# A change to a kernel

A Trainium2 kernel in raw Bass. Each change is traced through the code before it is run; then its result is given, and at the end why.

## The inputs

From the reference program:

~~~python
D_MODEL = 1024
BATCH = 1
SEQ = 512
DEPTH = 1
CHUNK = 64
D_MIX = D_MODEL
N_GROUPS = 4
GROUP_W = D_MIX // N_GROUPS
HEAD_DIM = 64
FOX_HEADS = GROUP_W // HEAD_DIM
FOX_DH = HEAD_DIM
Q_BLOCK = 128
FOX_BIAS_INIT = 2.0
GDN_HEADS = GROUP_W // HEAD_DIM
GDN_DK = HEAD_DIM
GDN_DV = HEAD_DIM
GDN_CONV = 4
HG_HEADS = GROUP_W // HEAD_DIM
HG_DK = HEAD_DIM
HG_DV = HEAD_DIM
HG_KW = HG_HEADS * HG_DK
GLA_HEADS = GROUP_W // HEAD_DIM
GLA_DV = HEAD_DIM
GLA_DK = HEAD_DIM // 2
GLA_KW = GLA_HEADS * GLA_DK
GLA_RANK = 16
GLA_NORM = 16.0
LA_BLOCK = 16
D_FF = ((8 * D_MODEL // 3 + 255) // 256) * 256
FFN_CONV = 3
EPS = 1e-6
IN_SIZES = (
    3 * GROUP_W, FOX_HEADS,
    3 * GROUP_W, GDN_HEADS, GDN_HEADS, GROUP_W,
    HG_KW, HG_KW, GROUP_W, GROUP_W,
    2 * GLA_KW, GROUP_W, GLA_RANK, GROUP_W,
)
IN_COLS = sum(IN_SIZES)
DEPTH_2 = 2
N_CONV_LAYERS = DEPTH_2 // 2
N_MLA_LAYERS = DEPTH_2 - N_CONV_LAYERS
CONV_WIDTH = 3
V_HEAD_DIM = 128
N_HEADS = D_MODEL // V_HEAD_DIM
def setup_inputs(seed=0):
    out = dict(first_inputs(seed))
    for name, value in second_inputs(seed + 1).items():
        if name != "x":
            out[name + "_2"] = value
    return out
def setup_inputs(seed=0):
    import zlib
    import numpy as np
    out = dict(_drawn_inputs(seed))
    spreads = {}
    factors = {'fox_b_f': 17.342,
     'gla_b_gk': 4.251,
     'ffn_conv_b': 3.886,
     'conv_norm_g_2': 4.487,
     'conv_ffn_norm_g_2': 27.13,
     'kv_norm_g_2': 40.593,
     'kv_latent_norm_g_2': 47.072,
     'mla_norm_g_2': 41.852,
     'mla_q_norm_g_2': 41.572,
     'mla_ffn_norm_g_2': 39.276,
     'final_norm_g_2': 7.994}
    for name, (base, spread) in spreads.items():
        noise = np.random.default_rng([zlib.crc32(name.encode()), seed]).standard_normal(out[name].shape)
        drawn = base * np.exp(spread * noise) if base else spread * noise
        out[name] = jnp.asarray(drawn.astype(out[name].dtype))
    for name, factor in factors.items():
        out[name] = (out[name] * factor).astype(out[name].dtype)
    return out
~~~

## The kernel

This version passes the check below. Parts that the changes do not touch are left out, as marked.

~~~python
import numpy as np
import concourse.bass as bass
from concourse import mybir
from contextlib import ExitStack
F32 = mybir.dt.float32
F32R = mybir.dt.float32r
I32 = mybir.dt.int32
ALU = mybir.AluOpType
ACT = mybir.ActivationFunctionType
AX = mybir.AxisListType
P = 128
T = 512
D = 1024
KT = D // P
TT = T // P
DH = 64
FF = 2816
FT = FF // P
THIRDS = ((0, 8), (8, 7), (15, 7))
GC = 64
# ... lines 21 to 26 left out
UNIT = KT * P
RAW = 4
PARTS = 2
_LEVELS = [1, 2, 4, 8, 16, 32]
_COLS = {}
def _lay():
    at = 0
# ... lines 34 to 48 left out
        at, n = _COLS[name]
# ... lines 50 to 92 left out
FIRST = {}
# ... lines 94 to 120 left out
        for part in range(3):
# ... lines 122 to 129 left out
    for part in range(2):
# ... lines 131 to 140 left out
LOADED = []
# ... lines 142 to 145 left out
class Steps:
    def __init__(self, sems, known):
        self.sems, self.known = sems, known
        self.count = dict.fromkeys(sems, 0)
        self.at, self.banks, self.ring, self.last = {}, {}, 0, {}
    def step(self, engine, name):
        assert name not in self.at, name
        self.count[engine] += 1
        self.at[name] = (engine, self.count[engine])
        return self.sems[engine], 1
    def after(self, name):
        if self.known is None:
            return self.sems["dve"], 1
        engine, value = self.known.at[name]
        return self.sems[engine], value
# ... lines 161 to 164 left out
        before = self.last.get(b)
        self.last[b] = key
        return b, before
    def bank(self, key):
        return self.known.banks[key] if self.known else 0
TILE0, NORM0, PAIR0, GATED0, XPART0 = {}, {}, {}, {}, {}
_tiles = _pairs = _gates = 0
for _s in ["w_out", "ffn1_up", "ffn1_down", "conv_in", "conv_out", "ffn2_up", "ffn2_down", "w_o", "ffn3_up", "ffn3_down"]:
    TILE0[_s] = _tiles
    if _s == "conv_in" or _s.endswith("_up"):
        _n = KT if _s == "conv_in" else FT
        PAIR0[_s], GATED0[_s] = _pairs, _gates
        _tiles += (3 if _s == "conv_in" else 2) * _n
        _pairs += _n
        _gates += 0 if _s == "conv_in" else _n
    else:
        NORM0[_s] = KT * len(NORM0)
        _tiles += KT
# ... lines 183 to 188 stand in the diff
    with ctx:
        def sb(name, shape, dt=F32, c=ctx):
            return c.enter_context(nc.sbuf_tensor(name, shape, dt))
        def sem(name):
            return ctx.enter_context(nc.semaphore(name))
        xT = sb("xT", [P, KT, T])
        xhi = sb("xhi", [P, KT, T], F32R)
        xlo = sb("xlo", [P, KT, T], F32R)
        raw = sb("raw", [P, RAW, UNIT])
        whi = sb("whi", [P, PARTS, UNIT], F32R)
        wlo = sb("wlo", [P, PARTS, UNIT], F32R)
# ... lines 200 to 202 left out
        sq = sb("sq", [P, 2, T])
        ssq = sb("ssq", [P, T])
        rs = sb("rs", [P, T])
        xg = sb("xg", [P, 2, T])
        stat = sb("stat", [P, 4, 4])
        credit = sb("credit", [P, 112])
        ps = ctx.enter_context(nc.psum_tensor("ps", [P, 8, T], F32))
        NRING = 6
        def acc(tile):
            return ps[:, tile % 2, :]
        def ring(b):
            return ps[:, 2 + b, :]
        def C(name):
            at, n = _COLS[name]
            return cst[:, at:at + n]
        def par(name, k=0):
            return pcol[:, _ROWS[name][0] + k:_ROWS[name][0] + k + 1]
        def tile_of(buf, m):
            return buf[:, bass.ds(m, 1), :].rearrange("p o t -> p (o t)")
        S = Steps({e: sem(f"{e}_steps") for e in ("pe", "act", "dve", "pool")}, known)
        step, after = S.step, S.after
        unit_loaded = [sem(f"unit_loaded{i}") for i in range(RAW)]
        hi_split, lo_split, unit_used = sem("hi_split"), sem("lo_split"), sem("unit_used")
        acc_free = sem("acc_free")
        x_hi, x_lo, squared, summed = sem("x_hi"), sem("x_lo"), sem("squared"), sem("summed")
# ... lines 228 to 233 stand in the diff
        pos_loaded, stored = sem("pos_loaded"), sem("stored")
        v, a, g, t_ = nc.vector, nc.scalar, nc.gpsimd, nc.tensor
        def f32(ap):
            return ap.bitcast(F32)
        def pe_ring(pe, key):
            b, before = S.take_bank(key, NRING)
            if before is not None:
                pe.wait_ge(*after(f"{before} taken"))
            return ring(b)
        def full(eng, key):
            eng.wait_ge(*after(f"{key} full"))
            return ring(S.bank(key))
        def unit_view(buf, u):
            _, kt, n, _ = UNITS[u]
            return buf[:, u % (RAW if buf is raw else PARTS), 0:kt * n].rearrange("p (k c) -> p k c", c=n)
        def is_past(u, i, per):
            return u + (per * i if isinstance(i, int) else 0) >= len(UNITS)
        def in_loop(value, i, per):
            return value if i is None else value + per * i
        def load_unit(sp, u):
            name, kt, n, pieces = UNITS[u]
            if u >= RAW:
                sp.wait_ge(lo_split, u - RAW + 1)
            at = 0
            for r0, c0, m in pieces:
                dst = unit_view(raw, u)[:, :, at:at + m]
                src = A[name][r0:r0 + kt * P, c0:c0 + m].rearrange("(k p) c -> p k c", p=P)
                sp.dma_start(dst, src).then_inc(unit_loaded[u % RAW], 16)
                at += m
        def load_loop(sp, stage, n_units, per, col):
            with sp.Fori(0, n_units // per) as i:
                for j in range(per):
# ... lines 266 to 268 left out
                    sp.wait_ge(lo_split, u - RAW + 1 + per * i)
                    src = A[name][r0:r0 + kt * P, bass.ds(col(i, j), n)].rearrange("(k p) c -> p k c", p=P)
                    sp.dma_start(unit_view(raw, u), src).then_inc(unit_loaded[u % RAW], 16)
        def elements(u, i, per):
            units = [UNITS[u]] + ([UNITS[u + per]] if i is not None and u + per < len(UNITS) else [])
            return max(kt * n for _, kt, n, _ in units)
        def split_hi(act, u, i=None, per=0):
            if is_past(u, i, per):
                return
            n = elements(u, i, per)
            act.wait_ge(unit_loaded[u % RAW], in_loop(LOADED[u], i, 16 * per // RAW))
            if u >= PARTS:
                act.wait_ge(unit_used, in_loop(u - PARTS + 1, i, per))
            a.activation(whi[:, u % PARTS, 0:n], raw[:, u % RAW, 0:n], ACT.Copy).then_inc(hi_split, 1)
        def split_lo(dve, u, i=None, per=0, e=v):
            if is_past(u, i, per):
                return
            n = elements(u, i, per)
            dve.wait_ge(hi_split, in_loop(u + 1, i, per))
            e.tensor_tensor(wlo[:, u % PARTS, 0:n], raw[:, u % RAW, 0:n], f32(whi[:, u % PARTS, 0:n]),
                            ALU.subtract).then_inc(lo_split, 1)
        def passes(out, wh, wl, xh, xl, first, last):
            t_.matmul(out, wh, xh, start=first, stop=False)
# ... lines 292 to 305 stand in the diff
            if ks is None or ks[1] == kt:
                last.then_inc(*(step("pe", full) if full else (unit_used, 1)))
        def pe_sum(pe, name, n0):
            out = pe_ring(pe, f"{name} sum")
            pe.wait_ge(summed, n0 + KT + 2)
            t_.matmul(out, C("ones"), ssq[:, :], start=True, stop=True).then_inc(*step("pe", f"{name} sum full"))
        def act_rstd(act, name, width, out, columns=T, table=True):
            key = f"{name} sum"
            if table:
                a.preload_act_table_set("natural_log_exp_and_others")
            bank = full(act, key)[:, 0:columns]
            a.activation(out, bank, ACT.Ln, scale=1.0 / width, bias=C("eps")).then_inc(*step("act", f"{key} taken"))
            act.wait_ge(*after(f"{key} taken"))
            a.activation(out, out, ACT.Exp, scale=-0.5).then_inc(*step("act", f"{name} rstd"))
        def dve_scale(dve, name, tiles, src, gain, hi, lo, rstd, r, before=None, unit=None):
            def low(k):
                dve.wait_ge(*after(f"{name} hi{k}"))
                v.tensor_tensor(lo[:, k, :], xg[:, k % 2, :], f32(hi[:, k, :]),
                                ALU.subtract).then_inc(*step("dve", f"{name} lo{k}"))
            dve.wait_ge(*after(rstd))
            if before:
                dve.wait_ge(*after(before))
            for k in range(tiles):
                if k >= 2:
                    dve.wait_ge(*after(f"{name} lo{k - 2}"))
# ... lines 331 to 343 left out
        def act_gained(act, name, k):
            a.activation(tile_of(xT if name == "final_norm_g_2" else xhi, k), tile_of(xT, k), ACT.Copy,
                         scale=gain_of(name, k)).then_inc(x_hi, 1)
# ... lines 347 to 359 left out
        def parts_of(name):
            return lambda pe, k: pe.wait_ge(x_lo, XPART0[name] + k + 1)
# ... lines 362 to 370 left out
        def pe_residual(pe, stage, thirds, x, ready, order=None):
            per, np_, tiles = round_of(thirds)
            parts = THIRDS if thirds else ((0, KT),)
            n0 = TILE0[stage]
            regained = x[0] is xhi
            def body(i, last, begin=0):
                for j in range(begin, per):
                    m, part = divmod(j, np_)
                    reads = last and j == per - 1
                    if part == 0:
                        pe.wait_ge(acc_free, n0 + m + 1 + tiles * i)
                    product(pe, FIRST[stage] + j, m, i, per, x, parts[part][0], part == 0, part == np_ - 1,
                            ready if m == 0 else None, order=None if reads else order, reads=reads)
            if x[0] is c_hi:
                for m, ks in ((0, (0, KT - 1)), (1, (0, KT // 2)), (0, (KT - 1, KT)), (1, (KT // 2, KT))):
                    if ks[0] == 0:
                        pe.wait_ge(acc_free, n0 + m + 1)
                    product(pe, FIRST[stage] + m, m, x=x, ready=ready if m == 0 else None, ks=ks)
                body(0, False, 2)
            with pe.Fori(x[0] is c_hi, KT // tiles - regained) as i:
                body(i, False)
            if regained:
                body(KT // tiles - 1, True)
        def act_residual(act, stage, thirds, gain, following=None):
            per, np_, tiles = round_of(thirds)
# ... lines 396 to 418 left out
        def dve_residual(dve, stage, thirds, gain, following=None):
# ... lines 420 to 463 left out
        def pe_up(pe, stage, name, gain, residual):
            n0 = TILE0[stage]
            def body(i, first):
                for j in range(4):
                    pe.wait_ge(acc_free, n0 + j + 1 + 4 * i)
                    product(pe, FIRST[stage] + j, j, i, 4, ready=parts_of(gain) if first and j == 0 else None)
                    if first and j == 0:
                        pe_sum(pe, name, NORM0[residual])
            body(0, True)
            with pe.Fori(1, FT // 2) as i:
                body(i, False)
        def act_up(act, stage, conv, h_hi, zS, yg, yu):
            u0, p0, n0 = FIRST[stage], PAIR0[stage], TILE0[stage]
            a.preload_act_table_set("silu_and_others")
            with act.Fori(0, FT // 2) as i:
                for j in range(4):
                    pair, is_up = j // 2, j % 2
                    m = pair + 2 * i
                    split_hi(act, u0 + j + 2, i, 4)
                    if conv:
                        mt = m + FT * is_up
                        act.wait_ge(prod_done, p0 + pair + 1 + 2 * i)
                        act.wait_ge(acc_free, n0 + j + 3 + 4 * i)
                        a.activation((yu if is_up else yg)[:, pair, :], zS[:, is_up, :], ACT.Identity,
                                     scale=ffn_w(2, mt), bias=ffn_b(mt)).then_inc(tap_done, 1)
                        if is_up:
                            act.wait_ge(conv_done, j + 2 + 4 * i)
                            a.activation(yg[:, pair, :], yg[:, pair, :], ACT.Silu).then_inc(gated, 1)
                    elif not is_up:
                        act.wait_ge(acc_free, n0 + j + 3 + 4 * i)
                        a.activation(yg[:, pair, :], zS[:, 0, :], ACT.Silu).then_inc(gated, 1)
                    if is_up:
                        act.wait_ge(prod_done, p0 + pair + 3 + 2 * i)
                        a.activation(tile_of(h_hi, m), xg[:, pair, :], ACT.Copy).then_inc(prod_hi, 1)
        def dve_up(dve, stage, conv, rstd, zS, yg, yu):
            u0, p0, n0 = FIRST[stage], PAIR0[stage], TILE0[stage]
            dve.wait_ge(*after(rstd))
            with dve.Fori(0, FT // 2) as i:
                for j in range(4):
                    pair, is_up = j // 2, j % 2
                    z = zS[:, is_up, :]
                    dve.wait_ge(unit_used, u0 + j + 1 + 4 * i)
                    if conv:
                        dve.wait_ge(conv_done, j + 1 + 4 * i)
                    else:
                        dve.wait_ge(prod_done, p0 + pair + 2 + 2 * i)
                    v.tensor_tensor(z, acc(j), rs[:, :], ALU.mult).then_inc(acc_free, 1)
                    split_lo(dve, u0 + j + 2, i, 4)
                    dve.wait_ge(acc_free, n0 + j + 3 + 4 * i)
                    if conv:
                        y, mt = (yu if is_up else yg)[:, pair, :], pair + 2 * i + FT * is_up
                        dve.wait_ge(tap_done, j + 1 + 4 * i)
                        v.scalar_tensor_tensor(y[:, 1:T], z[:, 0:T - 1], ffn_w(1, mt), y[:, 1:T], ALU.mult,
                                               ALU.add).then_inc(tap2_done, 1)
                        dve.wait_ge(tap2_done, j + 1 + 4 * i)
                        v.scalar_tensor_tensor(y[:, 2:T], z[:, 0:T - 2], ffn_w(0, mt), y[:, 2:T], ALU.mult,
                                               ALU.add).then_inc(conv_done, 1)
                    if is_up:
                        if conv:
                            dve.wait_ge(conv_done, j + 3 + 4 * i)
                        dve.wait_ge(gated, GATED0[stage] + pair + 1 + 2 * i)
# ... lines 525 to 530 stand in the diff
                for m in range(2):
                    pool.wait_ge(prod_hi, p0 + m + 1 + 2 * i)
                    g.tensor_tensor(tile_of(h_lo, m + 2 * i), xg[:, m, :], f32(tile_of(h_hi, m + 2 * i)),
                                    ALU.subtract).then_inc(prod_lo, 1)
        def pe_conv_in(pe):
            n0 = TILE0["conv_in"]
            def body(i, first):
                for j in range(12):
                    pe.wait_ge(acc_free, n0 + j + 1 + 12 * i)
                    product(pe, FIRST["conv_in"] + j, j, i, 12,
                            ready=parts_of("conv_norm_g_2") if first and j == 0 else None)
                    if first and j == 0:
                        pe_sum(pe, "conv norm", NORM0["ffn1_down"])
            body(0, True)
            with pe.Fori(1, KT // 4) as i:
                body(i, False)
        def act_conv_in(act, h_hi, zS, yS):
            u0, p0 = FIRST["conv_in"], PAIR0["conv_in"]
            with act.Fori(0, KT // 4) as i:
                for j in range(12):
                    m, part = divmod(j, 3)
                    split_hi(act, u0 + j + 2, i, 12)
                    if part == 2:
                        act.wait_ge(acc_free, TILE0["conv_in"] + j + 3 + 12 * i)
                        act.wait_ge(prod_done, p0 + m + 1 + 4 * i)
                        a.activation(yS[:, m % 2, :], zS[:, m % 2, :], ACT.Copy,
                                     scale=gain_of("conv_w_2", 2 * KT + m + 4 * i)).then_inc(tap_done, 1)
                        act.wait_ge(prod_done, p0 + m + 3 + 4 * i)
                        a.activation(tile_of(h_hi, m + 4 * i), xg[:, m % 2, :], ACT.Copy).then_inc(prod_hi, 1)
        def dve_conv_in(dve, bS, cS, zS, yS, r2):
            u0, p0, n0 = FIRST["conv_in"], PAIR0["conv_in"], TILE0["conv_in"]
            dve.wait_ge(*after("conv norm rstd"))
            v.tensor_tensor(r2[:, :], rs[:, :], rs[:, :], ALU.mult).then_inc(*step("dve", "conv norm rstd^2"))
            dve.wait_ge(*after("conv norm rstd^2"))
            with dve.Fori(0, KT // 4) as i:
                for j in range(12):
                    m, part = divmod(j, 3)
# ... lines 568 to 580 left out
                    c0 = 2 * FT + 2 * m + 8 * i
# ... lines 582 to 712 left out
        def pe_in(pe, u, ks=None):
# ... lines 714 to 721 left out
        def act_copy_in(act, u, dst, scale=1.0):
# ... lines 723 to 738 left out
        def dve_silu(dve, name, x, scale=1.0):
# ... lines 740 to 744 left out
        def act_head_norm(act, name, src, ready, scale, n=0):
# ... lines 746 to 767 left out
        def dve_head_norm(dve, name, src, gain, which=None):
# ... lines 769 to 894 left out
        HALF_T = T // 2
# ... lines 896 to 1181 left out
        def pe_la(pe, nm, also, unit):
            L = LA[nm]
# ... lines 1184 to 1278 left out
        def dve_la_setup(dve, nm):
            L = LA[nm]
# ... lines 1281 to 1301 left out
        def dve_la(dve, nm, also):
            L = LA[nm]
# ... lines 1304 to 1454 left out
        def attn_pe(pe, tag, heads, logits, values, PT, ready, between=None):
# ... lines 1456 to 1483 left out
        def attn_act(act, tag, heads, PT, each=None, start=None, behind=None):
# ... lines 1485 to 1513 left out
        def attn_dve(dve, tag, heads, each, between=None, behind=None):
# ... lines 1515 to 1559 left out
        def pe_fox(pe):
            def ready(pe, h):
# ... lines 1562 to 1600 left out
        def dve_fox(dve):
# ... lines 1602 to 1610 left out
            def gate(m):
# ... lines 1612 to 1614 left out
            for i in range(2):
                dve.wait_ge(*after(f"fox out rs{i}"))
# ... lines 1617 to 1626 left out
        def act_mix(act, tiles):
            for m in tiles:
                act.wait_ge(*after(f"mix{m}"))
                a.activation(xhi[:, m, :], mixT[:, m, :], ACT.Copy).then_inc(*step("act", f"mix hi{m}"))
        def dve_mix(dve, tiles):
            for m in tiles:
                dve.wait_ge(*after(f"mix hi{m}"))
                v.tensor_tensor(xlo[:, m, :], mixT[:, m, :], f32(xhi[:, m, :]),
                                ALU.subtract).then_inc(*step("dve", f"mix lo{m}"))
        mixers.close()
        ffn = ctx.enter_context(ExitStack())
        h_hi = sb("h_hi", [P, FT, T], F32R, ffn)
# ... lines 1639 to 1644 stand in the diff
        bS, cS, vS, yS = (sb(n, [P, 2, T], F32, conv) for n in ("bS", "cS", "vS", "yS"))
        r2 = sb("r2", [P, T], c=conv)
        conv.close()
        mla = ctx.enter_context(ExitStack())
        kn = sb("kn", [P, NH2, T], c=mla)
# ... lines 1650 to 1654 left out
        latent = ctx.enter_context(ExitStack())
# ... lines 1656 to 1661 left out
        ang, wrap = sb("ang", [P, 2, T], c=latent), sb("wrap", [P, T], c=latent)
        turns = sb("turns", [P, T], I32, latent)
        latent.close()
        attn = ctx.enter_context(ExitStack())
        PB["mla"] = sb("mla_P", [P, 4, T], c=attn)
# ... lines 1667 to 1677 stand in the diff
        for _g in range(2):
            MLA_TILES += [f"qp{2 * _g + p}" for p in range(2)] + [f"qn{4 * _g + h}" for h in range(4)]
        tile_no = {n: i for i, n in enumerate(MLA_TILES)}
        def mla_acc(name):
            return acc(tile_no[name])
# ... lines 1683 to 1685 left out
        def pe_latent_sum(pe, name, n):
            out = pe_ring(pe, f"{name} sum")
# ... lines 1688 to 1691 left out
        def act_latent_square(act, name, x, k, ready):
            act.wait_ge(*after(ready))
            a.activation(squares[name][:, k, :], x[:, k, :], ACT.Square).then_inc(*step("act", f"{name} square{k}"))
        def pe_mla(pe):
# ... lines 1696 to 1712 left out
            for h in range(NH2):
                pe_mla_wait(pe, f"kn{h}")
                product(pe, u + h // 4, tile_no[f"kn{h}"], x=(lhi, llo),
                        ready=(lambda pe, k: pe.wait_ge(*after(f"lat lo{k}"))) if h == 0 else None,
                        cols=P * (h % 4), full=f"kn{h} full" if h % 4 < 3 else None)
                if h == 3:
                    pe_latent_sum(pe, "cq", 3)
            for gr in range(2):
                pe.wait_ge(lo_split, u + 2 + gr + 1)
                wh, wl = (unit_view(b, u + 2 + gr) for b in (whi, wlo))
# ... lines 1723 to 1730 left out
            for gr in range(2):
                for p in range(2):
                    name = f"qp{2 * gr + p}"
                    pe_mla_wait(pe, name)
                    product(pe, u + 3 * gr, tile_no[name], x=(chi, clo), cols=P * p, full=f"{name} full" if p == 0 else None,
                            ready=(lambda pe, k: pe.wait_ge(*after(f"cq lo{k}"))) if name == "qp0" else None)
# ... lines 1737 to 1748 left out
            def ready(pe, h):
# ... lines 1750 to 1912 left out
        HALF = D // 2
# ... lines 1914 to 1939 left out
        def act_final(act):
            act_rstd(act, "final norm", D, final_rstd, TT)
            act.wait_ge(*after("final norm rstd"))
            for half, t in HALVES:
                if t % 2 == 0:
                    a.activation(fin[:, t, half * HALF:(half + 1) * HALF], final_full(act, half, t), ACT.Copy,
                                 scale=stat[:, t, 0:1]).then_inc(*step("act", f"final{half}{t} taken"))
# ... lines 1947 to 1953 left out
        def sp_final(sp):
            for half, t in HALVES:
                sp.wait_ge(*after(f"final{half}{t} taken"))
                cols = slice(half * HALF, (half + 1) * HALF)
# ... lines 1958 to 1963 left out
        def _(sp):
# ... lines 1965 to 1969 left out
            def up(i, j):
# ... lines 1971 to 1989 left out
        def _(pool):
# ... lines 1991 to 2003 left out
            pool_fox(pool)
            pool_load_again(pool)
            pool_residual(pool, "w_out", "mix1")
            pool_products(pool, "ffn1_up", FT, h_hi, h_lo)
# ... lines 2008 to 2018 stand in the diff
            pe_load(pe)
            for u in range(12):
                pe_in(pe, u)
            pe.wait_ge(cst_loaded, 16)
# ... lines 2023 to 2057 left out
            pe_fox(pe)
            pe_residual(pe, "w_out", False, (xhi, xlo), lambda pe, k: pe.wait_ge(*after(f"mix lo{k}")), MIX_ORDER)
            pe_up(pe, "ffn1_up", "norm2", "norm2_g", "w_out")
            def products(stage):
                return lambda pe, k: pe.wait_ge(prod_lo, PAIR0[stage] + k + 3)
# ... lines 2063 to 2074 stand in the diff
            act.dma_start(cst[:, 0:NCONST0], cst_d[:, 0:NCONST0]).then_inc(cst0_loaded, 16)
            load_rows(act)
            act_load(act)
            act.wait_ge(cst_loaded, 16)
            for u in range(9):
# ... lines 2080 to 2086 left out
                split_hi(act, u + 2)
            def unit(u):
                dst = (mx[:, 6, :], mx[:, 7, :], mixT[:, 0, :], mixT[:, 1, :], mixT[:, 6, :], mixT[:, 7, :])[u - 9]
                act_copy_in(act, u, dst, 32 ** -0.5 if u == 9 else 1.0)
                split_hi(act, u + 2)
# ... lines 2092 to 2149 left out
            act_fox(act)
            act_residual(act, "w_out", False, None, "norm2_g")
            act_rstd(act, "norm2", D, rs[:, :])
            act_up(act, "ffn1_up", True, h_hi, zS, yg, yu)
            act_residual(act, "ffn1_down", True, "conv_norm_g_2")
# ... lines 2155 to 2167 stand in the diff
        def _(dve):
            dve_load(dve)
            dve.wait_ge(cst_loaded, 16)
            for u in range(9):
                if u <= 5:
# ... lines 2173 to 2179 left out
                split_lo(dve, u + 2)
            split_lo(dve, 11)
            dve_gates(dve)
            split_lo(dve, 12)
# ... lines 2184 to 2230 left out
            def in_hg1(j):
                if j == 0:
                    split_lo(dve, 28)
                elif j == 1:
                    dve_fox_norm(dve, range(2))
                elif j == 3:
                    dve_fox_norm(dve, range(2, 4))
                    split_lo(dve, 29)
# ... lines 2239 to 2243 left out
            split_lo(dve, 30)
            dve_fox(dve)
            dve_mix(dve, MIX_ORDER[6:])
            dve_residual(dve, "w_out", False, None, "norm2_g")
            dve_up(dve, "ffn1_up", True, "norm2 rstd", zS, yg, yu)
# ... lines 2249 to 2259 stand in the diff
_OUT = (1, T, D)
def _program(nc, arrays, known):
    aps = {n: nc.dram_tensor(f"in_{n}", a.shape, mybir.dt.from_np(a.dtype), kind="ExternalInput").ap()
           for n, a in arrays.items()}
# ... lines 2264 to 2293 left out
~~~

## The check

Each version is built for the chip and then run in the instruction-level simulator with its race detector on. The run must end, and the outputs must be finite and agree with the reference within bounds. A version can fail by a data race, a semaphore race, a deadlock, NaN or inf, wrong values, a read of memory that it has not written, or a refusal by the build. The simulator fills memory that was never written with NaN and refuses most reads of bytes that still belong to an earlier tile.

## Change 1, to the kernel above

~~~diff
--- before.py
+++ after.py
@@ -183,6 +183,11 @@
 for _s in ["norm2_g", "conv_norm_g_2", "conv_ffn_norm_g_2", "kv_norm_g_2", "mla_norm_g_2", "mla_ffn_norm_g_2",
            "final_norm_g_2"]:
     XPART0[_s] = KT * len(XPART0)
+HU, HT = UNIT // 2, T // 2
+SEVEN_END = FT // 2 - 1
+SEVENS = SEVEN_END - 1
+SEVEN0 = {"ffn2_up": 0, "ffn3_up": 1}
+X_SUMS = ("t1", "t2", "t3", "t4")
 XREAD0 = {_s: (KT - 1) * _n for _n, _s in enumerate(["norm2_g", "mla_norm_g_2", "mla_ffn_norm_g_2"])}
 def build(nc, A, cst_d, out_d, known):
     ctx = ExitStack()
@@ -228,6 +233,9 @@
         tap_done, tap2_done, conv_done, gated = sem("tap_done"), sem("tap2_done"), sem("conv_done"), sem("gated")
         prod_done, prod_hi, prod_lo = sem("prod_done"), sem("prod_hi"), sem("prod_lo")
         x_read = sem("x_read")
+        sums_made, sums_hi, sums_lo = sem("sums_made"), sem("sums_hi"), sem("sums_lo")
+        block_done, block_kept, block_added = sem("block_done"), sem("block_kept"), sem("block_added")
+        S.sems["acc_free"] = acc_free
         x_loaded = [sem(f"x_loaded{i}") for i in range(TT)]
         cst0_loaded, cst_loaded = sem("cst0_loaded"), sem("cst_loaded")
         rows_loaded, small_loaded, x_again = sem("rows_loaded"), sem("small_loaded"), sem("x_again")
@@ -292,14 +300,14 @@
             t_.matmul(out, wh, xl, start=False, stop=False)
             return t_.matmul(out, wl, xh, start=False, stop=last)
         def product(pe, u, tile, i=None, per=0, x=(xhi, xlo), k0=0, start=True, stop=True, ready=None, cols=0,
-                    full=None, order=None, ks=None, reads=False):
+                    full=None, order=None, ks=None, reads=False, out=None):
             kt = UNITS[u][1]
             pe.wait_ge(lo_split, in_loop(u + 1, i, per))
             for n, k in list(enumerate(order or range(kt)))[slice(*(ks or (0, kt)))]:
                 if ready is not None:
                     ready(pe, k0 + k)
                 wh, wl = (unit_view(b, u)[:, k, cols:cols + P] for b in (whi, wlo))
-                last = passes(acc(tile), wh, wl, x[0][:, k0 + k, :], x[1][:, k0 + k, :],
+                last = passes(acc(tile) if out is None else out, wh, wl, x[0][:, k0 + k, :], x[1][:, k0 + k, :],
                               start and n == 0, stop and n == kt - 1)
                 if reads and n < kt - 1:
                     last.then_inc(x_read, 1)
@@ -525,6 +533,231 @@
                         dve.wait_ge(prod_lo, p0 + pair + 1 + 2 * i)
                         v.tensor_tensor(xg[:, pair, :], yg[:, pair, :], yu[:, pair, :] if conv else z,
                                         ALU.mult).then_inc(prod_done, 1)
+        def nth(stage, it, each):
+            return each * (SEVENS * SEVEN0[stage] + it - 1)
+        def w_part(buf, more, u, name):
+            g0, u0 = buf[:, u % PARTS, :], buf[:, (u + 1) % PARTS, :]
+            return {"g0": g0[:, 0:HU], "g1": g0[:, HU:UNIT], "s3": u0[:, 0:HU], "u1": u0[:, HU:UNIT],
+                    "s1": more[:, 0, :], "s2": more[:, 1, :], "s4": more[:, 2, :]}[name]
+        def x_part(name):
+            if name in X_SUMS:
+                n = X_SUMS.index(name)
+                return [b[:, n, :, :] for b in (t_hi, t_lo)]
+            k0, c0 = {"x11": (0, 0), "x21": (4, 0), "x22": (4, HT)}[name]
+            return [b[:, k0:k0 + 4, c0:c0 + HT] for b in (xhi, xlo)]
+        def seven_bank(stage, n):
+            b, at = {"m1": (0, 0), "m6": (1, 0), "m2": (1, HT), "m5": (2, 0), "m3": (3, 0), "m7": (4, 0), "m4": (5, 0)}[n]
+            return ring(S.bank(f"{stage} bank{b}"))[:, at:at + HT]
+        def pair_bank(stage, odd, j):
+            return ring(S.bank(f"{stage} bank{j}")) if odd else acc(j)
+        def pe_pair(pe, stage, u, i, odd, ready=None, also=None):
+            n0 = TILE0[stage]
+            for j in range(2):
+                if i is not None or u:
+                    pe.wait_ge(acc_free, in_loop(n0 + u, i, 4))
+                else:
+                    pe.wait_ge(acc_free, n0 + j + 1)
+                product(pe, FIRST[stage] + u + j, j, i, 4, ready=None if j else ready,
+                        out=pair_bank(stage, odd, j))
+                if also and j == 0:
+                    also()
+        def pe_seven(pe, stage, it):
+            u, n0 = FIRST[stage] + 2, TILE0[stage]
+            def multiply(n, w, x):
+                (xh, xl), wh, wl = x_part(x), w_part(whi, w_hi, u, w), w_part(wlo, w_lo, u, w)
+                for k in range(4):
+                    cols = slice(k * P, (k + 1) * P)
+                    last = passes(seven_bank(stage, n), wh[:, cols], wl[:, cols], xh[:, k, :], xl[:, k, :],
+                                  k == 0, k == 3)
+                return last
+            pe.wait_ge(acc_free, n0 + 2 + 4 * it)
+            pe.wait_ge(sums_lo, nth(stage, it, 2) + 2)
+            multiply("m1", "g0", "x11").then_inc(block_done, 1)
+            multiply("m6", "s2", "t2")
+            multiply("m5", "s1", "t1").then_inc(block_done, 1)
+            multiply("m2", "g1", "x21").then_inc(unit_used, 1)
+            pe.wait_ge(lo_split, u + 4 * it + 1)
+            multiply("m3", "s4", "x22").then_inc(block_done, 1)
+            pe.wait_ge(lo_split, u + 4 * it + 2)
+            multiply("m7", "s3", "t3").then_inc(block_done, 1)
+            multiply("m4", "u1", "t4").then_inc(unit_used, 1)
+        def pe_up_seven(pe, stage, name, gain, residual):
+            n0 = TILE0[stage]
+            for n in range(NRING):
+                pe_ring(pe, f"{stage} bank{n}")
+                S.at[f"{stage} bank{n} taken"] = ("acc_free", n0 + 2 * FT + 2)
+            pe_pair(pe, stage, 0, None, False, parts_of(gain), lambda: pe_sum(pe, name, NORM0[residual]))
+            pe_pair(pe, stage, 2, None, True)
+            for n in X_SUMS:
+                pe.wait_ge(*after(f"{stage} {n} lo"))
+            with pe.Fori(1, SEVEN_END) as it:
+                pe_pair(pe, stage, 0, it, False)
+                pe_seven(pe, stage, it)
+            for odd in range(2):
+                pe_pair(pe, stage, 4 * SEVEN_END + 2 * odd, None, odd)
+        def act_x_sums(act, stage, gain):
+            act.wait_ge(unit_used, FIRST[stage])
+            act.wait_ge(acc_free, TILE0[stage] + 2)
+            for k in range(4):
+                last = a.activation(tf["t3"][:, k, :], xT[:, k, HT:T], ACT.Copy, scale=par(gain, k))
+            last.then_inc(*step("act", f"{stage} x12"))
+            act.wait_ge(*after(f"{stage} d1"))
+            for k in range(4):
+                last = a.activation(tf["t1"][:, k, :], tf["t1"][:, k, :], ACT.Copy, scale=par(gain, k))
+            last.then_inc(*step("act", f"{stage} t1"))
+        def act_x_sums_hi(act, stage, names):
+            for n in names:
+                act.wait_ge(*after(f"{stage} {n}"))
+                a.activation(t_hi[:, X_SUMS.index(n), :, :], tf[n], ACT.Copy).then_inc(*step("act", f"{stage} {n} hi"))
+        def dve_x_sums(dve, stage, gain):
+            dve.wait_ge(unit_used, FIRST[stage])
+            dve.wait_ge(acc_free, TILE0[stage] + 2)
+            v.tensor_tensor(tf["t1"], xT[:, 0:4, HT:T], xT[:, 0:4, 0:HT],
+                            ALU.subtract).then_inc(*step("dve", f"{stage} d1"))
+            for name, c0, less, ready in (("t3", HT, "t3", "x12"), ("t2", HT, "t1", "t1"), ("t4", 0, "t2", "t2")):
+                dve.wait_ge(*after(f"{stage} {ready}"))
+                for k in range(4):
+                    last = v.scalar_tensor_tensor(tf[name][:, k, :], xT[:, 4 + k, c0:c0 + HT], par(gain, 4 + k),
+                                                  tf[less][:, k, :], ALU.mult, ALU.subtract)
+                last.then_inc(*step("dve", f"{stage} {name}"))
+        def dve_x_sum_lo(dve, stage, n):
+            dve.wait_ge(*after(f"{stage} {n} hi"))
+            at = X_SUMS.index(n)
+            v.tensor_tensor(t_lo[:, at, :, :], tf[n], f32(t_hi[:, at, :, :]),
+                            ALU.subtract).then_inc(*step("dve", f"{stage} {n} lo"))
+        def act_silu_gate(act, stage, u, i, odd, zS, yg):
+            act.wait_ge(acc_free, in_loop(TILE0[stage] + u + 3, i, 4))
+            a.activation(yg[:, odd, :], zS[:, 0, :], ACT.Silu).then_inc(gated, 1)
+        def act_seven(act, stage, it, zS, yg):
+            u, n0 = FIRST[stage] + 2, TILE0[stage]
+            split_hi(act, u - 1, it, 4)
+            act.wait_ge(sums_made, nth(stage, it, 4) + 2)
+            a.activation(w_hi[:, 0:2, :], xg[:, :, :], ACT.Copy).then_inc(sums_hi, 1)
+            split_hi(act, u, it, 4)
+            act_silu_gate(act, stage, 0, it, 0, zS, yg)
+            act.wait_ge(sums_made, nth(stage, it, 4) + 4)
+            a.activation(w_hi[:, 2, :], raw[:, u % RAW, HU:UNIT], ACT.Copy).then_inc(sums_hi, 1)
+            split_hi(act, u + 1, it, 4)
+            act.wait_ge(block_done, nth(stage, it, 4) + 1)
+            a.activation(kept["m1"], seven_bank(stage, "m1"), ACT.Copy).then_inc(block_kept, 1)
+            split_hi(act, u + 2, it, 4)
+            act_silu_gate(act, stage, 2, it, 1, zS, yg)
+        def act_up_seven(act, stage, h, h_hi, zS, yg):
+            u0 = FIRST[stage]
+            a.preload_act_table_set("silu_and_others")
+            for j in range(4):
+                if j < 3:
+                    split_hi(act, u0 + j + 2)
+                if j % 2 == 0:
+                    act_silu_gate(act, stage, j, None, j // 2, zS, yg)
+                if j == 0:
+                    act_x_sums_hi(act, stage, ("t4",))
+            with act.Fori(1, SEVEN_END) as it:
+                act_seven(act, stage, it, zS, yg)
+            u = 4 * SEVEN_END
+            split_hi(act, u0 + u + 1)
+            for j, tiles in enumerate((range(0, 6), range(6, 12), range(12, 17), range(17, 21))):
+                for m in tiles:
+                    act_product_hi(act, stage, m, h, h_hi)
+                split_hi(act, u0 + u + j + 2)
+                if j % 2 == 0:
+                    act_silu_gate(act, stage, u + j, None, j // 2, zS, yg)
+            act_product_hi(act, stage, FT - 1, h, h_hi)
+        def act_product_hi(act, stage, m, h, h_hi):
+            act.wait_ge(prod_done, PAIR0[stage] + m + 3)
+            a.activation(h_hi[:, m, :], h[:, m, :], ACT.Copy).then_inc(prod_hi, 1)
+        def pool_products_late(pool, stage, h, h_hi, h_lo):
+            for m in range(FT):
+                pool.wait_ge(prod_hi, PAIR0[stage] + m + 1)
+                g.tensor_tensor(h_lo[:, m, :], h[:, m, :], f32(h_hi[:, m, :]), ALU.subtract).then_inc(prod_lo, 1)
+        def dve_w_sums(dve, stage, it):
+            u = FIRST[stage] + 2
+            gate, up = raw[:, u % RAW, :], raw[:, (u + 1) % RAW, :]
+            for n in range(2):
+                dve.wait_ge(unit_loaded[(u + n) % RAW], in_loop(LOADED[u + n], it, 64 // RAW))
+            v.tensor_tensor(xg[:, 0, :], up[:, 0:HU], up[:, HU:UNIT], ALU.add).then_inc(sums_made, 1)
+            dve.wait_ge(sums_made, nth(stage, it, 4) + 1)
+            v.tensor_tensor(xg[:, 1, :], xg[:, 0, :], gate[:, 0:HU], ALU.subtract).then_inc(sums_made, 1)
+            v.tensor_tensor(up[:, 0:HU], gate[:, 0:HU], up[:, 0:HU], ALU.subtract).then_inc(sums_made, 1)
+            dve.wait_ge(sums_hi, nth(stage, it, 2) + 1)
+            v.tensor_tensor(w_lo[:, 0:2, :], xg[:, :, :], f32(w_hi[:, 0:2, :]), ALU.subtract).then_inc(sums_lo, 1)
+        def dve_gate_lo(dve, stage, it):
+            u = FIRST[stage] + 2
+            part = raw[:, u % RAW, HU:UNIT]
+            dve.wait_ge(hi_split, u + 4 * it + 1)
+            v.tensor_tensor(wlo[:, u % PARTS, :], raw[:, u % RAW, :], f32(whi[:, u % PARTS, :]),
+                            ALU.subtract).then_inc(sums_lo, 1)
+            dve.wait_ge(sums_lo, nth(stage, it, 2) + 2)
+            v.tensor_tensor(part, part, xg[:, 1, :], ALU.subtract).then_inc(sums_made, 1)
+        def dve_last_sum_lo(dve, stage, it):
+            u = FIRST[stage] + 2
+            dve.wait_ge(sums_hi, nth(stage, it, 2) + 2)
+            v.tensor_tensor(w_lo[:, 2, :], raw[:, u % RAW, HU:UNIT], f32(w_hi[:, 2, :]),
+                            ALU.subtract).then_inc(lo_split, 1)
+        def dve_up_unit(dve, stage, u, i, j, odd, zS):
+            at = in_loop(PAIR0[stage] + u // 2 + 2, i, 2)
+            dve.wait_ge(unit_used, in_loop(FIRST[stage] + u + j + 1, i, 4))
+            dve.wait_ge(prod_done, at)
+            v.tensor_tensor(zS[:, j, :], pair_bank(stage, odd, j), rs[:, :], ALU.mult).then_inc(acc_free, 1)
+        def dve_product(dve, stage, u, i, odd, h, zS, yg):
+            dve.wait_ge(acc_free, in_loop(TILE0[stage] + u + 4, i, 4))
+            dve.wait_ge(gated, in_loop(GATED0[stage] + u // 2 + 1, i, 2))
+            v.tensor_tensor(tile_of(h, in_loop(u // 2, i, 2)), yg[:, odd, :], zS[:, 1, :],
+                            ALU.mult).then_inc(prod_done, 1)
+        def dve_seven(dve, stage, it, h, zS, yg):
+            u = FIRST[stage] + 2
+            d0, a0 = nth(stage, it, 4), nth(stage, it, 7)
+            split_lo(dve, u - 1, it, 4)
+            dve_w_sums(dve, stage, it)
+            dve_up_unit(dve, stage, 0, it, 0, 0, zS)
+            dve_gate_lo(dve, stage, it)
+            dve_last_sum_lo(dve, stage, it)
+            dve_up_unit(dve, stage, 0, it, 1, 0, zS)
+            dve_product(dve, stage, 0, it, 0, h, zS, yg)
+            split_lo(dve, u + 1, it, 4)
+            dve.wait_ge(block_kept, nth(stage, it, 1) + 1)
+            dve.wait_ge(unit_used, u + 4 * it + 1)
+            v.tensor_tensor(kept["u2"], seven_bank(stage, "m6"), kept["m1"], ALU.add).then_inc(block_added, 1)
+            v.tensor_tensor(zS[:, 0, 0:HT], seven_bank(stage, "m2"), kept["m1"], ALU.add).then_inc(block_added, 1)
+            dve.wait_ge(block_added, a0 + 1)
+            v.tensor_tensor(kept["u4"], seven_bank(stage, "m5"), kept["u2"], ALU.add).then_inc(block_added, 1)
+            split_lo(dve, u + 2, it, 4)
+            dve.wait_ge(block_done, d0 + 3)
+            dve.wait_ge(block_added, a0 + 3)
+            v.tensor_tensor(zS[:, 0, HT:T], seven_bank(stage, "m3"), kept["u4"], ALU.add).then_inc(block_added, 1)
+            dve.wait_ge(block_added, a0 + 4)
+            v.tensor_tensor(zS[:, 0, :], zS[:, 0, :], rs[:, :], ALU.mult).then_inc(acc_free, 1)
+            dve.wait_ge(block_done, d0 + 4)
+            v.tensor_tensor(kept["u3"], seven_bank(stage, "m7"), kept["u2"], ALU.add).then_inc(block_added, 1)
+            dve.wait_ge(block_added, a0 + 5)
+            v.tensor_tensor(zS[:, 1, HT:T], seven_bank(stage, "m5"), kept["u3"], ALU.add).then_inc(block_added, 1)
+            dve.wait_ge(unit_used, u + 4 * it + 2)
+            v.tensor_tensor(zS[:, 1, 0:HT], seven_bank(stage, "m4"), kept["u3"], ALU.add).then_inc(block_added, 1)
+            dve.wait_ge(block_added, a0 + 7)
+            v.tensor_tensor(zS[:, 1, :], zS[:, 1, :], rs[:, :], ALU.mult).then_inc(acc_free, 1)
+            dve_product(dve, stage, 2, it, 1, h, zS, yg)
+        def dve_up_seven(dve, stage, gain, rstd, h, zS, yg):
+            u0 = FIRST[stage]
+            dve_x_sums(dve, stage, gain)
+            dve.wait_ge(*after(rstd))
+            for n in range(4):
+                odd, j = divmod(n, 2)
+                dve_up_unit(dve, stage, 2 * odd, None, j, odd, zS)
+                if n < 3:
+                    split_lo(dve, u0 + n + 2)
+                dve_x_sum_lo(dve, stage, ("t1", "t3", "t2", "t4")[n])
+                if j:
+                    dve_product(dve, stage, 2 * odd, None, odd, h, zS, yg)
+            with dve.Fori(1, SEVEN_END) as it:
+                dve_seven(dve, stage, it, h, zS, yg)
+            u = 4 * SEVEN_END
+            split_lo(dve, u0 + u + 1)
+            for n in range(4):
+                odd, j = divmod(n, 2)
+                dve_up_unit(dve, stage, u + 2 * odd, None, j, odd, zS)
+                split_lo(dve, u0 + u + n + 2)
+                if j:
+                    dve_product(dve, stage, u + 2 * odd, None, odd, h, zS, yg)
         def pool_products(pool, stage, n, h_hi, h_lo):
             p0 = PAIR0[stage]
             with pool.Fori(0, n // 2) as i:
@@ -1639,6 +1872,15 @@
         h_lo = sb("h_lo", [P, FT, T], F32R, ffn)
         zS, yg, yu = (sb(n, [P, 2, T], F32, ffn) for n in ("zS", "yg", "yu"))
         ffn.close()
+        seven = ctx.enter_context(ExitStack())
+        h = sb("h", [P, FT, T], F32, seven)
+        t_hi, t_lo = (sb(n, [P, 4, 4, HT], F32R, seven) for n in ("t_hi", "t_lo"))
+        w_hi, w_lo = (sb(n, [P, 3, HU], F32R, seven) for n in ("w_hi", "w_lo"))
+        zS3, yg3 = (sb(n, [P, 2, T], F32, seven) for n in ("zS3", "yg3"))
+        seven.close()
+        tf = {n: h[:, FT - 8 + 2 * i:FT - 6 + 2 * i, :].rearrange("p a (b t) -> p (a b) t", t=HT)
+              for i, n in enumerate(X_SUMS)}
+        kept = {"m1": sq[:, 0, 0:HT], "u4": sq[:, 0, HT:T], "u2": sq[:, 1, 0:HT], "u3": sq[:, 1, HT:T]}
         conv = ctx.enter_context(ExitStack())
         c_hi = sb("c_hi", [P, KT, T], F32R, conv)
         c_lo = sb("c_lo", [P, KT, T], F32R, conv)
@@ -1667,11 +1909,6 @@
         mla_PT = sb("mla_PT", [P, 2, TT, T], c=attn)
         attn.close()
         mla.close()
-        ffn3 = ctx.enter_context(ExitStack())
-        h3_hi = sb("h3_hi", [P, FT, T], F32R, ffn3)
-        h3_lo = sb("h3_lo", [P, FT, T], F32R, ffn3)
-        zS3, yg3 = (sb(n, [P, 2, T], F32, ffn3) for n in ("zS3", "yg3"))
-        ffn3.close()
         fin = sb("fin", [P, TT, D])
         MLA_TILES = [f"dkv{i}" for i in range(3)] + [f"dq{i}" for i in range(3)] + [f"kn{h}" for h in range(NH2)]
         MLA_TILES += [f"v{g}{t}" for g in range(2) for t in range(TT)]
@@ -2008,11 +2245,11 @@
             pool_residual(pool, "ffn1_down", "norm2 sum full")
             pool_products(pool, "conv_in", KT, c_hi, c_lo)
             pool_residual(pool, "conv_out", "conv norm sum full")
-            pool_products(pool, "ffn2_up", FT, h_hi, h_lo)
+            pool_products_late(pool, "ffn2_up", h, h_lo, h_hi)
             pool_residual(pool, "ffn2_down", "ffn2 norm sum full")
             pool_mla(pool)
             pool_residual(pool, "w_o", "mla norm sum full")
-            pool_products(pool, "ffn3_up", FT, h3_hi, h3_lo)
+            pool_products_late(pool, "ffn3_up", h, h_lo, h_hi)
             pool_residual(pool, "ffn3_down", "ffn3 norm sum full")
         @block.tensor
         def _(pe):
@@ -2063,12 +2300,12 @@
             pe_residual(pe, "ffn1_down", True, (h_hi, h_lo), products("ffn1_up"))
             pe_conv_in(pe)
             pe_residual(pe, "conv_out", False, (c_hi, c_lo), products("conv_in"))
-            pe_up(pe, "ffn2_up", "ffn2 norm", "conv_ffn_norm_g_2", "conv_out")
-            pe_residual(pe, "ffn2_down", True, (h_hi, h_lo), products("ffn2_up"))
+            pe_up_seven(pe, "ffn2_up", "ffn2 norm", "conv_ffn_norm_g_2", "conv_out")
+            pe_residual(pe, "ffn2_down", True, (h_lo, h_hi), products("ffn2_up"))
             pe_mla(pe)
             pe_residual(pe, "w_o", False, (xhi, xlo), lambda pe, k: pe.wait_ge(*after(f"mla O{k} taken")))
-            pe_up(pe, "ffn3_up", "ffn3 norm", "mla_ffn_norm_g_2", "w_o")
-            pe_residual(pe, "ffn3_down", True, (h3_hi, h3_lo), products("ffn3_up"))
+            pe_up_seven(pe, "ffn3_up", "ffn3 norm", "mla_ffn_norm_g_2", "w_o")
+            pe_residual(pe, "ffn3_down", True, (h_lo, h_hi), products("ffn3_up"))
             pe_final(pe)
         @block.scalar
         def _(act):
@@ -2155,13 +2392,17 @@
             act_rstd(act, "conv norm", D, rs[:, :])
             act_conv_in(act, c_hi, vS, yS)
             act_residual(act, "conv_out", False, "conv_ffn_norm_g_2")
+            act_x_sums(act, "ffn2_up", "conv_ffn_norm_g_2")
+            act_x_sums_hi(act, "ffn2_up", ("t1", "t3", "t2"))
             act_rstd(act, "ffn2 norm", D, rs[:, :])
-            act_up(act, "ffn2_up", False, h_hi, zS, yg, yu)
+            act_up_seven(act, "ffn2_up", h, h_lo, zS3, yg3)
             act_residual(act, "ffn2_down", True, "kv_norm_g_2")
             act_mla(act)
             act_residual(act, "w_o", False, None, "mla_ffn_norm_g_2")
+            act_x_sums(act, "ffn3_up", "mla_ffn_norm_g_2")
+            act_x_sums_hi(act, "ffn3_up", ("t1", "t3", "t2"))
             act_rstd(act, "ffn3 norm", D, rs[:, :])
-            act_up(act, "ffn3_up", False, h3_hi, zS3, yg3, None)
+            act_up_seven(act, "ffn3_up", h, h_lo, zS3, yg3)
             act_residual(act, "ffn3_down", True, "final_norm_g_2")
             act_final(act)
         @block.vector
@@ -2249,11 +2490,11 @@
             dve_residual(dve, "ffn1_down", True, "conv_norm_g_2")
             dve_conv_in(dve, bS, cS, vS, yS, r2)
             dve_residual(dve, "conv_out", False, "conv_ffn_norm_g_2")
-            dve_up(dve, "ffn2_up", False, "ffn2 norm rstd", zS, yg, yu)
+            dve_up_seven(dve, "ffn2_up", "conv_ffn_norm_g_2", "ffn2 norm rstd", h, zS3, yg3)
             dve_residual(dve, "ffn2_down", True, "kv_norm_g_2")
             dve_mla(dve)
             dve_residual(dve, "w_o", False, None, "mla_ffn_norm_g_2")
-            dve_up(dve, "ffn3_up", False, "ffn3 norm rstd", zS3, yg3, None)
+            dve_up_seven(dve, "ffn3_up", "mla_ffn_norm_g_2", "ffn3 norm rstd", h, zS3, yg3)
             dve_residual(dve, "ffn3_down", True, None)
             dve_final(dve)
     return S
~~~

### Trace

1. Hunks in order.
 - Constants: `HU = 512`, `HT = 256`, `SEVEN_END = 10`, `SEVENS = 9`, `SEVEN0`, `X_SUMS`.
 - Semaphores `sums_made/hi/lo` and `block_done/kept/added`; `S.sems["acc_free"] = acc_free`.
 - `product` gains `out=`.
 - New helpers for a seven-multiplication up stage on PE, ACT, DVE and Pool. They use ring banks (`bank0..5`), `xg`, `sq`, `raw`, `whi/wlo`, `w_hi/w_lo`, `t_hi/t_lo` and `h`.
 - SBUF scope `seven` added after `ffn.close()`, with views `tf` and `kept`; scope `ffn3` removed.
 - Pool, PE, ACT and DVE programs: `ffn2_up` and `ffn3_up` use the new helpers, and the down stages read `(h_lo, h_hi)`.

2. Space, per partition. `seven`: `h` 22·512·4 = 45056; `t_hi`, `t_lo` 16384 each; `w_hi`, `w_lo` 6144 each; `zS3`, `yg3` 4096 each. The sum is 98304. The scope `ffn`, closed just before it, takes 2·45056 + 3·4096 = 102400. The new scope is smaller than one that already fits, so space closes.

3. Aliasing. `seven` starts where `ffn` started, so `h` lies on `h_hi`, while `h_lo` (45056 to 90112) lies exactly on `t_hi`, `t_lo`, `w_hi`, `w_lo`. Can `act_product_hi` write `h_lo` while PE still reads `t_hi`? In the tail, `split_hi(act, u0 + 41)` waits `unit_used >= u0 + 40`, which the last `m4` multiply (unit u0+39) raises. The tail's products read `xhi/xlo`. This closes.

4. `acc_free` scale. The old `dve_up` waits `n0 + j + 3` after freeing tile j, so the count is n0+2 on entering a stage and n0+46 after its 44 tiles. `pe_pair` at u = 0, trip i waits n0+4i, which means tiles up to 4(i−1)+1 are freed, so `acc(0)` and `acc(1)` are free. `pe_seven` waits n0+2+4·it: it=1 gives n0+6, the four opening tiles; it=9 gives n0+38, everything through tile 35. The tail pair u=42 waits n0+42, tiles through 39. These loop counts close.

5. The opening of `pe_up_seven` on PE, for `ffn2_up`:
 `for n in range(NRING): pe_ring(pe, f"{stage} bank{n}")`, each followed by `S.at[f"{stage} bank{n} taken"] = ("acc_free", n0 + 2 * FT + 2)`.
 With NRING = 6, six keys are taken. The printed end of the allocator is `before = self.last.get(b); self.last[b] = key`, and its choice of b stands in lines left out. The names `ring` and `NRING` and the banks 2..7 indicate a cyclic choice. The new code also needs six distinct banks, as it keeps odd pairs and the blocks in banks 0 to 5. So after the loop every ring bank has a `ffn2_up bankN` key as its last holder.
 Each of these six waits looks back at an earlier, different key, so the loop itself can pass.

6. The next PE call is `pe_pair(pe, stage, 0, None, False, parts_of(gain), lambda: pe_sum(...))`. After the product of j = 0, `also()` runs `pe_sum`, whose first line is `out = pe_ring(pe, f"{name} sum")`. This is a seventh take from six banks. Does it find a holder that is still busy?
 In cyclic order it gets the bank of `ffn2_up bank0`, so `before = "ffn2_up bank0"`, not None. `pe.wait_ge(*after("ffn2_up bank0 taken"))` follows. In the build that uses `known`, `after` returns `self.sems["acc_free"]` with value n0 + 2·22 + 2 = n0+46. Whichever of the six banks is chosen, the value is the same.

7. Can `acc_free` reach n0+46 while PE stands there? PE has issued one product, tile 0. The count is n0+2, and 44 more increments are due from DVE in this stage. `dve_up_seven` runs `dve_x_sums`, then `dve.wait_ge(*after(rstd))` before its first `dve_up_unit`. The step `ffn2 norm rstd` comes from `act_rstd`, whose `full(act, key)` waits for `ffn2 norm sum full`. That step is attached only to the matmul of `pe_sum`, which is behind PE's wait.
 The cycle is: PE waits for DVE's 44 frees; DVE waits for ACT's rstd; ACT waits for PE's sum. Even without the rstd link, PE would have to issue tiles 1 to 43 after this wait.
 Could another engine raise `acc_free`? The only increments of the stage in the new code are in `dve_up_unit` and the two scaling lines of `dve_seven`, all on DVE after the rstd wait. The suspicion stands: the stage cannot advance.

8. Is `after` perhaps harmless because of the first build? With `known is None` it returns `dve, 1`; the printed `else` path with known steps uses `known.at`, where the override is stored. `step` never writes a `bankN taken` name, so no other value replaces n0+46.

9. Remaining places, briefly. Sharing of bank 1 by `m6` and `m2`: `m6` is complete in issue order before `m2` starts, and the Trainium skill's PSUM page says a `first_mm` clears bits over the bank, not data, so `m6` keeps its values. DVE reads both after `unit_used` rises on `m2`, and matmuls complete in order. This closes.

10. Weight sums. `dve_w_sums` writes `xg[:, 0]`, waits `sums_made` +1, then `xg[:, 1]` and `up[:, 0:HU]`. ACT reads `xg` after +2. In-order completion counts `sums_made` at +3 for s3, then +4 for s4; `w_hi[:, 2]` waits +4. `lo_split` rises in the order u−1, u (`dve_last_sum_lo`), u+1, u+2, so the loader's count keeps its meaning. This closes.

11. The odd opening pair: `pe_pair(pe, stage, 2, None, True)` waits only n0+2, already true at entry, and writes ring banks 0 and 1. If the sum lay in bank 0, this would overwrite it before ACT's read unless ordered. PE never gets there, so this ranks behind the cycle of step 7.

12. Operands. `multiply` uses 128-column F32R weights and 256-column moving operands into half a bank; ACT and DVE touch PSUM, Pool only SBUF. `w_hi[:, 0:2, :]` and `xg` both have [P, 2, 512]. No refusal appears.

13. Weighing. Step 7 holds on every schedule and is met at the first tile of `ffn2_up`, before the code of steps 10 and 11. The one dependence on an unprinted line is the choice of bank, and any choice among six freshly taken banks leads to the same wait. Forecast: PE waits for `acc_free` at n0+46 while DVE and ACT wait for PE's sum, so the run deadlocks.

Verdict before the run: it deadlocks (chance of passing: 4 in 100).

### Result

The version deadlocked.

~~~text
DeadlockException: Deadlock detected!
simulate(): machine quiescent with 20 timeline(s) still parked — deadlock:
  core 0 I-1078: parked on SemWait { wait: SyncWait { sync_type: semaphore, id: 121, ant_name: Some("prod_hi"), wait_mode: sem_ge_imm, wait_value: Some(31), wait_reg: None }, receive_overhead_ns: 35 }
  core 0 I-12255: parked on SemWait { wait: SyncWait { sync_type: semaphore, id: 101, ant_name: Some("act_steps"), wait_mode: sem_ge_imm, wait_value: Some(281), wait_reg: None }, receive_overhead_ns: 11 }
  core 0 I-13450: parked on SemWait { wait: SyncWait { sync_type: semaphore, id: 109, ant_name: Some("lo_split"), wait_mode: sem_ge_reg, wait_value: None, wait_reg: Some("SP_tmp_470") }, receive_overhead_ns: 0 }
[cut]
~~~

## Why change 1 failed

Another version passed the same check. Against the failing version:

~~~diff
--- before.py
+++ after.py
@@ -583,10 +583,10 @@
             multiply("m4", "u1", "t4").then_inc(unit_used, 1)
         def pe_up_seven(pe, stage, name, gain, residual):
             n0 = TILE0[stage]
+            pe_pair(pe, stage, 0, None, False, parts_of(gain), lambda: pe_sum(pe, name, NORM0[residual]))
             for n in range(NRING):
                 pe_ring(pe, f"{stage} bank{n}")
                 S.at[f"{stage} bank{n} taken"] = ("acc_free", n0 + 2 * FT + 2)
-            pe_pair(pe, stage, 0, None, False, parts_of(gain), lambda: pe_sum(pe, name, NORM0[residual]))
             pe_pair(pe, stage, 2, None, True)
             for n in X_SUMS:
                 pe.wait_ge(*after(f"{stage} {n} lo"))
~~~

The rule comes from the code: a `pe_ring` take waits for the `taken` mark of that bank's last holder. `pe_up_seven` first takes all six ring banks (`NRING = 6`) and records `S.at[f"{stage} bank{n} taken"] = ("acc_free", n0 + 2 * FT + 2)`, the end of the stage.

The following `pe_pair` issues tile 0 and then calls `pe_sum`, a seventh take. `TILE0["ffn2_up"]` is 92, so PE waits for `acc_free` at 138 while it stands at 94. The 44 missing increments are DVE's. DVE first waits for `ffn2 norm rstd`, which ACT computes after `ffn2 norm sum full`, a mark on the matmul behind PE's wait.

The message fits: `PAIR0["ffn2_up"]` is 30, so `prod_hi` 31 is Pool's first wait in `pool_products_late` for that stage. The `act_steps` 281 wait is likely DVE's for the rstd, and the `lo_split` wait likely SP's loader. PE's own line is not among those printed.

The repair moves `pe_pair` with its `pe_sum` before the six takes. The sum then waits only on an older holder, and the take of its bank waits for the sum's own `taken`. This cures the cycle. A chip would hang too, since no engine could supply the increments.

The trace in hindsight. Step 7 decided it, built on the seventh take in step 6: n0+46 against n0+2, with all 44 increments behind the sum. Steps 5 and 6 lean on the bank choice in left-out lines, but step 6 shows that any of the six banks gives the same wait.

The result settles the cycle. The passing version keeps the code of steps 2, 3, 9, 10 and 12, so its simulator pass supports those closings without settling a chip.

Step 11's conditional overwrite of the sum does not remain there: the sum is taken first, and the six `pe_ring` takes that follow wait for its `taken` before the odd pair writes. In the failing version it was not run.

To carry over. When a change reserves every bank of a ring until the end of a stage, look for any later take from that ring within the stage, and check whether the increments that release the banks depend on that take.
